# A change to a kernel

A Trainium2 kernel in raw Bass. Each change is traced through the code before it is run; then its result is given, and at the end why.

## The inputs

From the reference program:

~~~python
D_MODEL = 1024
BATCH = 1
SEQ = 256
DEPTH = 1
HEAD_DIM = 64
ROPE_THETA = 10000.0
EPS = 1e-6
NEG_INF = -1e30
DIL_GROUPS = ((128, 1), (512, 4), (2048, 16))
N_DIL_GROUPS = 3
DIL_HEADS_PER_GROUP = 4
DIL_HEADS = N_DIL_GROUPS * DIL_HEADS_PER_GROUP
DIL_WIDTH = DIL_HEADS * HEAD_DIM
DIL_OUT = DIL_HEADS_PER_GROUP * HEAD_DIM
DIFF_HEADS = D_MODEL // (2 * HEAD_DIM)
DIFF_QK_WIDTH = DIFF_HEADS * 2 * HEAD_DIM
DIFF_V_WIDTH = DIFF_HEADS * 2 * HEAD_DIM
DIFF_Q_BLOCK = 128
N_BRANCHES = 2
GATE_WIDTH = N_BRANCHES * D_MODEL
IN_WIDTH = 3 * DIL_WIDTH + 2 * DIFF_QK_WIDTH + DIFF_V_WIDTH + GATE_WIDTH
IN_SPLITS = (DIL_WIDTH, 2 * DIL_WIDTH, 3 * DIL_WIDTH,
             3 * DIL_WIDTH + DIFF_QK_WIDTH,
             3 * DIL_WIDTH + 2 * DIFF_QK_WIDTH,
             3 * DIL_WIDTH + 2 * DIFF_QK_WIDTH + DIFF_V_WIDTH)
PEER_HEADS = 8
PEER_N_KEYS = 128
PEER_N_EXPERTS = PEER_N_KEYS * PEER_N_KEYS
PEER_TOPK = 16
PEER_QUERY_DIM = 256
PEER_CHUNK = 128
CHUNK = 64
def setup_inputs(seed=0):
    out = dict(first_inputs(seed))
    for name, value in second_inputs(seed + 1).items():
        if name != "x":
            out[name + "_2"] = value
    return out
def setup_inputs(seed=0):
    import zlib
    import numpy as np
    out = dict(_drawn_inputs(seed))
    spreads = {}
    factors = {'norm1_g': 4.375,
     'b_gate': 6.56,
     'qn_a': 7.009,
     'kn_a': 8.0,
     'qn_b': 7.135,
     'kn_b': 8.0,
     'lam_q1': 2.89,
     'lam_q2': 8.0,
     'lam_k2': 4.349,
     'subln_g': 4.967,
     'norm2_g': 2.798,
     'hgrn_norm_2': 3.943,
     'xattn_norm_2': 7.337,
     'mem_norm_2': 3.67,
     'b_group_2': 23.988,
     'b_expert_2': 45.721,
     'final_norm_2': 8.021,
     'ffn_norm_2': 7.932}
    for name, (base, spread) in spreads.items():
        noise = np.random.default_rng([zlib.crc32(name.encode()), seed]).standard_normal(out[name].shape)
        drawn = base * np.exp(spread * noise) if base else spread * noise
        out[name] = __import__('jax').numpy.asarray(drawn.astype(out[name].dtype))
    for name, factor in factors.items():
        out[name] = (out[name] * factor).astype(out[name].dtype)
    return out
~~~

## The kernel

This version passes the check below. Parts that the changes do not touch are left out, as marked.

~~~python
import concourse.bass as bass
from concourse import mybir
from contextlib import ExitStack
import math
P = 128
S = 256
TT = S // P
D = 1024
DC = D // P
HD = 64
A_SLOTS, A_GROUPS = 4, 3
A_HEADS = A_SLOTS * A_GROUPS
# ... lines 13 to 15 left out
A_W = A_HEADS * HD
B_HEADS = 8
QK_W = 2 * A_W + 2 * D
# ... lines 19 to 22 left out
QKT_FIRST, QKT_ALL = 8, QK_W // P // 4 * TT
QK_HEADS = QK_W // HD
# ... lines 25 to 105 left out
def hybrid_block_then_mixer_memory_moe_kernel(nc, io):
# ... lines 107 to 110 left out
    with ctx:
# ... lines 112 to 135 left out
        plo = sb("plo", [P, 2, 512], f32r)
        ident = sb("ident", [P, P])
        iota = sb("iota", [P, S])
        SM = sb("SM", [P, 288])
        with nc.sbuf_tensor("BIG", [P, 16384], f32) as big_tensor:
            BIG = big_tensor
        whi_b = sb("whi_b", [P, 2, UW], f32r)
        wlo_b = sb("wlo_b", [P, 2, UW], f32r)
        whi_c = sb("whi_c", [P, 2, UW], f32r)
        wlo_c = sb("wlo_c", [P, 2, UW], f32r)
        ps = ctx.enter_context(nc.psum_tensor("ps", [P, 8, 512], f32))
        used_cols = [0]
        def col(n):
            used_cols[0] += n
            return SM[:, used_cols[0] - n:used_cols[0]]
        pidx = col(1)
        pidx_i = col(1).bitcast(i32)
        cT, siluc = col(DC), col(DC)
        sumsq, meansq, std, rstd = col(TT), col(TT), col(TT), col(TT)
        half_sq = col(2 * TT)
        pos_i, pos = col(TT).bitcast(i32), col(TT)
        lam2, lam = col(2), col(1)
        a_nmax, a_sum, a_rec = col(2), col(2), col(2)
        b_max, b_sum, b_rec = col(8), col(8), col(16)
        qk_stat = col(2 * QK_HEADS)
        ob_stat = col(TT * B_HEADS)
        conv_w = col(12)
        lb2, lb, omlb = col(2 * RH), col(RH), col(RH)
        warm = col(1)
        x_max, x_sum, x_rec = col(TT * XH), col(TT * XH), col(TT * XH)
        r_stat = col(8 * TT)
        big = BIG[:, :]
        mid = MID[:, :]
        mod = MOD[:, :].rearrange("p (m d) -> p m d", m=6)
        sh1, sc1, g1, sh2, sc2, g2 = (mod[:, m, :] for m in range(6))
        ada_raw = [big[:, c * UW:(c + 1) * UW] for c in range(DC - 1)] + [mid[:, 0:UW]]
        ADA_LOADS = ((0, 1), (1, 2), (2, 4), (4, 6), (6, 7), (7, 8))
        ADA_BY_PE = (1, 3, 4, 6), (1, 3)
        silu_cols = mid[:, UW:UW + DC * P].rearrange("p (c n) -> p c n", c=DC)
        b_ada_row = MOD[0:1, 0:UW]
        ada_in = {c: k for k, (first, last) in enumerate(ADA_LOADS) for c in range(first, last)}
        def ada_landed(c, h):
            first, last = ADA_LOADS[ada_in[c]]
            return ada_loaded[ada_in[c]], 16 * (last - first) * (h + 1)
        def both_halves(rows, h):
            return rows.rearrange("p (k h n) -> p k h n", k=2, h=2)[:, :, h, :]
        first_shift, first_scale = ([ps[:, 6 * h + k, :] for h in range(2)] for k in range(2))
        first_rows = first_shift + first_scale
        ada_acc = [mid[:, 3072:3072 + UW], None, big[:, UW:UW + D]]
        mid_acc = big[:, 0:TT * IN_W].rearrange("p (t n) -> p t n", t=TT)[:, :, QK_W - 512:QK_W], big[:, 14848:15360]
        ADA_PE = (0, 512, D)
        first_w = MOD[:, UW:2 * UW]
        ones = big[:, 16128:16128 + P]
        proj = big[:, 0:TT * IN_W].rearrange("p (t n) -> p t n", t=TT)
        lam_vec = big[:, 14848:15104].rearrange("p (k d) -> p k d", k=4)
        qk_gain = big[:, 15104:15360].rearrange("p (k d) -> p k d", k=4)
        subln = col(1)
        inv_freq = big[:, 15488:15520]
        oa = big[:, 15520:15520 + TT * 256].rearrange("p (t n) -> p t n", t=TT)
        b_gate = mid[:, 4096:4096 + GL_W]
        gain = mid[:, 6144:7168]
        masks = MOD[:, 0:768]
        wrap, query_tok = MOD[:, 768:769], MOD[:, 769:770]
        v_class = H[:, :, 0:A_W]
        rope_c = MOD[:, 1024:1536].rearrange("p (t k d) -> p t k d", t=TT, k=4)
        rope_s = MOD[:, 1536:2048].rearrange("p (t k d) -> p t k d", t=TT, k=4)
        silu_wide = MOD[:, 1024:2048].rearrange("p (c n) -> p c n", c=DC)
        ROPES = ((0, 0, 24), (1, 0, 24), (0, 24, QK_HEADS), (1, 24, QK_HEADS))
        rots = [mid[:, at:at + (b - a) * HD].rearrange("p (h d) -> p h d", d=HD)
                for at, (_, a, b) in zip((0, 2048, 0, 2048), ROPES)]
        ang = mid[:, 6144:6208].rearrange("p (t d) -> p t d", t=TT)
        cos = mid[:, 6208:6272].rearrange("p (t d) -> p t d", t=TT)
        sin = mid[:, 6272:6336].rearrange("p (t d) -> p t d", t=TT)
        atmp = mid[:, 6336:6400].rearrange("p (t d) -> p t d", t=TT)
        key_i = mid[:, 6400:6656].bitcast(i32)
        mtmp_i = mid[:, 6656:6912].bitcast(i32)
        qkT = mid[:, 0:NQK * S].rearrange("p (b t) -> p b t", b=NQK)
        a_s = [big[:, i * 512:(i + 1) * 512] for i in range(2)]
        a_pT = [big[:, 1024 + i * 512:1536 + i * 512] for i in range(2)]
        def by_class(cols):
            return cols.rearrange("p c (a r) -> p c r a", r=CLASSES)
        def qkT_rows(b4, t):
            out, got = qkT[:, 4 * b4:4 * b4 + 4, :], ps[:, 4 + (TT * b4 + t) % 4, :].rearrange("p (b t) -> p b t", b=4)
            if 4 * b4 >= 2 * A_W // P:
                return out[:, :, t * P:(t + 1) * P], got
            n = P // CLASSES
            return out.rearrange("p b (r a) -> p b r a", r=CLASSES)[:, :, :, t * n:(t + 1) * n], by_class(got)
        b_p = [big[:, IN_W + i * 512:IN_W + (i + 1) * 512] for i in range(2)]
        b_p2 = [big[:, IN_W + 1024 + i * 512:IN_W + 1536 + i * 512] for i in range(2)]
        b_pT = [big[:, IN_W + 2048 + i * 512:IN_W + 2560 + i * 512] for i in range(2)]
        ob_sq = big[:, 15360:15488], big[:, 16256:16384]
        mixed = big[:, 0:2048].rearrange("p (t n) -> p t n", t=TT)
        shift_rows = mid[:, 4096:4096 + P]
        shift_spread = mid[:, 4224:4224 + D].rearrange("p (c n) -> p c n", c=DC)
        lin_tmp = [mid[:, i * 512:(i + 1) * 512] for i in range(2)]
        qT = big[:, 0:NHH * S].rearrange("p (b t) -> p b t", b=NHH)
        keysT = big[:, 4096:4096 + NHH * N_KEYS].rearrange("p (b n) -> p b n", b=NHH)
        score = [mid[:, t * 2048:(t + 1) * 2048] for t in range(TT)]
        cand = big[:, 0:PH * PAIRS].rearrange("p (h n) -> p h n", h=PH)
        pair_f = [big[:, 512 + i * P:640 + i * P] for i in range(3)] + [ps[:, 7, i * P:(i + 1) * P] for i in range(2)]
        top_v = [MOD[:, 2048 + t * 256:2304 + t * 256].rearrange("p (b k) -> p b k", b=NHH) for t in range(TT)]
        top_i = [MOD[:, 2560 + t * 256:2816 + t * 256].bitcast(u32).rearrange("p (b k) -> p b k", b=NHH)
                 for t in range(TT)]
        top_f = ps[:, 6, 2 * P:4 * P].rearrange("p (h s k) -> p h s k", h=PH, s=2)
        best_v = MOD[:, 3328:3456].rearrange("p (h k) -> p h k", h=PH)
        best_i = MOD[:, 3456:3584].bitcast(u32).rearrange("p (h k) -> p h k", h=PH)
        half_i = MOD[:, 3584:3712].bitcast(u32)
        quarter_i = big[:, 1024:1152].bitcast(u32)
        half_f = [ps[:, 6, i * P:(i + 1) * P] for i in range(2)]
        route = MOD[:, 0:768].rearrange("p (t q k) -> p t q k", t=TT, q=3)
        gate_e = [route[:, t, 2, :].rearrange("p (h k) -> p h k", h=PH) for t in range(TT)]
        gate_s, gate_r = ([MOD[:, 1792 + 16 * t + 8 * k:1800 + 16 * t + 8 * k] for t in range(TT)] for k in range(2))
        routeT = MOD[:, 1024:1792].rearrange("p (q t) -> p q t", q=3)
        G = big.rearrange("p (j t) -> p j t", t=S)
        one_a = [mid[:, i * 1024:(i + 1) * 1024].rearrange("p (t n) -> p t n", t=GT) for i in range(2)]
        one_b = [mid[:, 2048 + i * 1024:3072 + i * 1024].rearrange("p (t n) -> p t n", t=GT) for i in range(2)]
        g_stage = [a.rearrange("p (j t) -> p j t", t=GC)
                   for a in (H[:, :, :].rearrange("p t n -> p (t n)"), MOD[:, 2048:4096])]
        g_spill = nc.dram_tensor("g_spill", (S // GC, P, N_KEYS // 2, GC), f32).ap()
        act_s = [mid[:, 4096 + i * 512:4608 + i * 512] for i in range(2)]
        act_w = [mid[:, 5120 + i * 512:5632 + i * 512] for i in range(2)]
        early = act_w + act_s + [a[:, i * 512:(i + 1) * 512] for a in (gain, MOD[:, 4096:5120]) for i in range(2)]
        s_spill = nc.dram_tensor("s_spill", (EARLY - KEPT, P, 512), f32).ap()
        def early_bank(i):
            return 4 + i % 2 if i < FIRST - 2 else i % 2
        def early_in(i):
            return early[i] if i < KEPT else early[KEPT + i % 2]
        def early_out(i):
            return early[i] if i < KEPT else early[4 + (i + 2 - KEPT) % 4]
        mixT = big[:, 0:20 * S].rearrange("p (b t) -> p b t", b=20)
        conv_phi, conv_plo = (a[:, :, :].rearrange("p j (c t) -> p (j c) t", t=S) for a in (phi, plo))
        cb, cc, cx, hq, hz = (mixT[:, 4 * k:4 * k + 4, :] for k in range(5))
        hv = big[:, 5120:6144].rearrange("p (t n) -> p t n", t=TT)
        hg = big[:, 6144:7168].rearrange("p (t n) -> p t n", t=TT)
        conv_u = big[:, 7168:8192].rearrange("p (b t) -> p b t", b=4)
        conv_y = big[:, 8192:9216].rearrange("p (b t) -> p b t", b=4)
        sig = big[:, 9216:10240].rearrange("p (b t) -> p b t", b=4)
        dec = big[:, 10240:11264].rearrange("p (b t) -> p b t", b=4)
        rk = big[:, 11264:12288].rearrange("p (b t) -> p b t", b=4)
        lev_e = [big[:, 12288 + i * 1024:13312 + i * 1024].rearrange("p (b t) -> p b t", b=4) for i in range(2)]
        lev_q = big[:, 14336:15360].rearrange("p (b t) -> p b t", b=4)
        lev_k = big[:, 15360:16384].rearrange("p (b t) -> p b t", b=4)
        lmask = mid[:, 0:1024].rearrange("p (l t) -> p l t", l=8)
        rsc = mid[:, 2048:3072].rearrange("p (t h n) -> p t h n", t=TT, h=RH)
        rsc_x = mid[:, 3072:3584].rearrange("p (h n) -> p h n", h=RH)
        keep = mid[:, 3584:3840]
        lint = mid[:, 3840:3968].bitcast(i32)
        lsh = mid[:, 3968:4096].bitcast(i32)
        lup = mid[:, 4096:4224]
        hnorm = mid[:, 4608:5120]
        ro = mid[:, 5120:6144].rearrange("p (t n) -> p t n", t=TT)
        mem = MOD[:, 0:2048].rearrange("p (t n) -> p t n", t=TT)
        kT = MOD[:, 2048:4096].rearrange("p (b t) -> p b t", b=DC)
        vm = MOD[:, 4096:6144].rearrange("p (t n) -> p t n", t=TT)
        xqT = big[:, 0:2048].rearrange("p (b t) -> p b t", b=DC)
        x_p = [big[:, 2048 + h * 512:2560 + h * 512] for h in range(XH)]
        x_pT = [big[:, 4096 + h * 512:4608 + h * 512].rearrange("p (k t) -> p k t", k=TT) for h in range(XH)]
        wr = mid[:, 4608:4608 + DC * P].rearrange("p (c n) -> p c n", c=DC)
# ... lines 294 to 317 left out
        before = lup
# ... lines 319 to 334 left out
        dve_chain, act_chain = sem("dve_chain"), sem("act_chain")
# ... lines 336 to 350 left out
        a_scored, a_masked, a_prob, a_tr, a_trT, a_pv, a_out = (
            sem("a_scored"), sem("a_masked"), sem("a_prob"), sem("a_tr"), sem("a_trT"), sem("a_pv"), sem("a_out"))
# ... lines 353 to 443 left out
        def _(sp):
# ... lines 445 to 503 left out
            def load(m, unit):
                if m >= RAW_RING:
                    sp.wait_ge(m_lo, halves_before(m - RAW_RING, 1) + 1)
                elif m >= 4:
# ... lines 508 to 532 left out
        def _(pool):
            nc.gpsimd.iota(iota[:, :], [[1, S]], base=0, channel_multiplier=0,
                           allow_small_or_imprecise_dtypes=True).then_inc(consts_ready, 1)
            nc.gpsimd.iota(pidx, [[0, 1]], base=0, channel_multiplier=1,
# ... lines 537 to 603 left out
        def _(act):
# ... lines 605 to 610 left out
            def hi(u, off=0, at=None, at_off=None):
# ... lines 612 to 616 left out
                elif s >= 3:
# ... lines 618 to 624 left out
            def norm(j, src, ready, counts):
                if j:
                    act.wait_ge(consts_ready, 3)
                    nc.scalar.activation(warm, pidx, ACT.Sqrt)
# ... lines 629 to 634 left out
            def root_table():
                act.wait_ge(consts_ready, 3)
                nc.scalar.activation(warm, pidx, ACT.Sqrt)
            def half_square(j, t, h, src, ready, count):
# ... lines 639 to 647 left out
                nc.scalar.activation(std[:, t:t + 1], half_sq[:, 2 * t + 1:2 * t + 2], ACT.Sqrt, scale=1.0 / D,
                                     bias=meansq[:, t:t + 1]).then_inc(norm_std, 1)
            def tr_high(t, first=0, groups=None):
                for k in range(T_GROUPS[t]) if groups is None else groups:
# ... lines 652 to 658 left out
                    nc.scalar.activation(thi[:, chunks, tokens], ps[:, tr_bank(t, k), :].rearrange(
                        "p (c t) -> p c t", t=tokens.stop - tokens.start), ACT.Copy,
                        scale=subln if t == T_OB else 1.0).then_inc(tr_hi, 1)
# ... lines 662 to 674 left out
            hi(U_IN + 2, 0, in_at(2), 0)
            act.dma_start(lam_vec, io["lam"].partition_broadcast(P)).then_inc(rows_loaded, 16)
            act.dma_start(qk_gain, io["qk_gain"].partition_broadcast(P)).then_inc(rows_loaded, 16)
            act.dma_start(subln, io["subln"].rearrange("(p a) -> p a", a=1)).then_inc(rows_loaded, 16)
            act.dma_start(inv_freq, io["inv_freq"].partition_broadcast(P)).then_inc(rows_loaded, 16)
            act.dma_start(pos_i, io["positions"]).then_inc(rows_loaded, 16)
            def in_high(k):
                if k < U_PA - U_IN:
                    hi(U_IN + k, 0, in_at(k), 0)
            def in_out(b):
                w = 512 if b < IN_BLOCKS else 256
                if b == 11:
                    act.wait_ge(acc_free, 2 * b)
                for t in range(TT):
                    evac(2 * b + t, min(U_IN + max(2 * b + 1, 2), U_PA - 1), proj[:, t, 512 * b:512 * b + w], width=w)
            def in_block(b):
                if b > 1:
                    in_high(2 * b + 2)
                in_high(2 * b + 3)
                if b == 0:
                    in_high(4)
                in_out(b)
            def squares(k):
                t, a, b = ROPES[k]
                nc.scalar.activation(rots[k], proj[:, t, a * HD:b * HD].rearrange("p (h d) -> p h d", d=HD),
                                     ACT.Square).then_inc(qk_sq, 1)
            def roots(k):
                t, a, b = ROPES[k]
                stat = qk_stat[:, t * QK_HEADS + a:t * QK_HEADS + b]
                act.wait_ge(qk_ms, k + 1)
                nc.scalar.activation(stat, stat, ACT.Sqrt).then_inc(qk_std, 1)
            in_block(0)
            in_block(1)
            act.wait_ge(angles_ready, 1)
            nc.scalar.activation(sin, ang, ACT.Sin).then_inc(sincos_ready, 1)
            nc.scalar.activation(cos, atmp, ACT.Sin).then_inc(sincos_ready, 1)
            act.wait_ge(small_logs, 1)
            nc.scalar.activation(lam2, lam2, ACT.Exp).then_inc(small_exps, 1)
            in_block(2)
            act.wait_ge(acc_free, 2 * 3)
            squares(0)
            squares(1)
            in_block(3)
            roots(0)
            in_block(4)
            in_block(5)
            roots(1)
            in_block(6)
            act.wait_ge(acc_free, 2 * (QK_W // 512))
            act.wait_ge(rope_done, 1)
            squares(2)
            in_high(16)
            in_high(17)
            act.wait_ge(rope_done, 2)
            squares(3)
            roots(2)
            in_high(18)
            in_high(19)
            in_high(20)
            in_high(21)
            in_high(22)
            in_high(23)
            roots(3)
            in_block(11)
            in_block(12)
            in_block(13)
            act.wait_ge(acc_free, 2 * -(-(QK_W + GL_W) // 512))
            for t in range(TT):
                nc.scalar.activation(proj[:, t, GL0:GL0 + GL_W], proj[:, t, GL0:GL0 + GL_W],
                                     ACT.Sigmoid).then_inc(gate_ready, 1)
            in_block(14)
            def qkT_copy(g):
                act.wait_ge(qkT_done, g + 1)
                out, got = qkT_rows(g // TT, g % TT)
                nc.scalar.activation(out, got, ACT.Copy).then_inc(qkT_even, 1)
            def a_exp(i):
# ... lines 751 to 758 stand in the diff
            for i in range(A_SLOTS * TT):
                if i + 1 < A_SLOTS * TT:
                    a_exp(i + 1)
                act.wait_ge(a_tr, i + 1)
                nc.scalar.activation(a_pT[i % 2], ps[:, 4 + i % 2, :], ACT.Copy).then_inc(a_trT, 1)
            def b_copy(h):
                act.wait_ge(heads_tr, h + 1)
                nc.scalar.activation(b_pT[h % 2], ps[:, 4, :], ACT.Copy).then_inc(heads_trT, 1)
            def b_exp(h):
                act.wait_ge(b_bias, h + 1)
                if h >= 2:
                    act.wait_ge(heads_tr, h - 1)
                for t in range(TT):
                    for m in range(2):
                        k = 4 * (h % 2) + 2 * m + t
                        nc.scalar.activation((b_p, b_p2)[m][h % 2][:, t * S:(t + 1) * S],
                                             ps[:, 2 * (h % 2) + m, t * S:(t + 1) * S], ACT.Exp,
                                             bias=b_max[:, k:k + 1], scale=HD ** -0.5,
                                             accum_out=b_sum[:, k:k + 1]).then_inc(heads_prob, 1)
            def b_rows(h):
                act.wait_ge(b_pv, h + 1)
                for t in range(TT):
                    got, r = ps[:, 5, t * P:(t + 1) * P], b_rec[:, 4 * (h % 4) + t:4 * (h % 4) + t + 1]
                    nc.scalar.activation(H[:, t, h * P:(h + 1) * P], got, ACT.Copy, scale=r).then_inc(b_out, 1)
                    k = t * B_HEADS + h
                    if h:
                        act.wait_ge(b_out, 2 * TT * (h - 1) + 2 * (t + 1))
                    nc.scalar.activation(ob_sq[t], got, ACT.Square, scale=r, accum_out=ob_stat[:, k:k + 1]).then_inc(b_out, 1)
            b_exp(0)
            b_exp(1)
            for h in range(B_HEADS):
                b_copy(h)
                if h:
                    b_rows(h - 1)
                if h + 2 < B_HEADS:
                    b_exp(h + 2)
            hi(U_PA)
            b_rows(B_HEADS - 1)
            tr_high(T_OA)
            root_table()
            act.wait_ge(ob_ms, 1)
            nc.scalar.activation(ob_stat, ob_stat, ACT.Sqrt).then_inc(ob_std, 1)
            hi(U_PB)
            tr_high(T_OB)
            hi(U_PA + 2)
            hi(U_PB + 2)
            hi(U_PB + 3)
            used(U_PB + 2)
            tr_high(T_MIXED, groups=(0, 1))
            hi(U_WO)
            hi(U_WO + 1)
            tr_high(T_MIXED, groups=(2, 3))
            hi(U_WO + 2)
            hi(U_WO + 3)
            for t in range(TT):
                half_square(1, t, 0, X, x_ready, t + 1)
            hi(U_WQ)
            root_table()
            for t in range(TT):
                half_square(1, t, 1, X, x_ready, 2 + t + 1)
            tr_high(T_H2)
            hi(U_WQ + 1)
            hi(U_WQ + 2)
            hi(U_WQ + 3)
            def head_scores(h):
                act.wait_ge(keys_scored, h + 1)
                nc.scalar.activation(mid[:, 0:TT * 2048].rearrange("p (t n) -> p t n", t=TT)[:, :, 256 * h:256 * (h + 1)],
                                     ps[:, n_scores(h) % 4, :].rearrange("p (t n) -> p t n", t=TT), ACT.Copy
                                     ).then_inc(acc_free, 1)
            for h in range(PH):
                evac(n_query(h), U_WQ + h, qT[:, 2 * h:2 * h + 2, :].rearrange("p b t -> p (b t)"))
                hi(U_WQ + h + 4)
                if h:
                    head_scores(h - 1)
            head_scores(PH - 1)
            def kept_exps():
                for t in range(TT):
                    act.wait_ge(gate_shift, t + 1)
                    nc.scalar.activation(gate_e[t], gate_e[t], ACT.Exp).then_inc(gate_exp, 1)
# ... lines 838 to 846 left out
            for i in range(FIRST - 1):
# ... lines 848 to 854 left out
                elif i >= FIRST - 2:
# ... lines 856 to 909 left out
            for u in range(MIX_T):
                hi(U_MIX + u + 2)
                evac(N_MT + u, U_MIX + u, mixT[:, 2 * u:2 * u + 2, :].rearrange("p b t -> p (b t)"))
                if u == 1:
                    act.wait_ge(small_logs, 2)
                    nc.scalar.activation(lb, lb, ACT.Exp).then_inc(small_exps, 1)
# ... lines 916 to 919 left out
            nc.scalar.activation(rk, hz, ACT.Sigmoid, scale=-1.0).then_inc(z_sig, 1)
# ... lines 921 to 926 left out
            def level_exp(l):
# ... lines 928 to 930 left out
                nc.scalar.activation(lev_e[l % 2], lev_e[l % 2], ACT.Exp, scale=-1.0).then_inc(lev_exp, 1)
# ... lines 932 to 943 left out
            def memory(u):
                if u < 4:
                    evac(N_K + u, U_KV + u, kT[:, 2 * u:2 * u + 2, :].rearrange("p b t -> p (b t)"))
                elif u % 2:
# ... lines 948 to 977 left out
            def x_exp(h):
                act.wait_ge(x_bias, h + 1)
                for t in range(TT):
                    k = TT * h + t
                    nc.scalar.activation(x_p[h][:, t * S:(t + 1) * S], ps[:, 4 + h, t * S:(t + 1) * S], ACT.Exp,
                                         bias=x_max[:, k:k + 1], scale=XD ** -0.5, accum_out=x_sum[:, k:k + 1]
# ... lines 984 to 1046 left out
            nc.scalar.activation(r_prob, r_log, ACT.Exp).then_inc(small_exps, 1)
# ... lines 1048 to 1090 left out
        def _(dve):
# ... lines 1092 to 1224 left out
            mark(nc.vector.tensor_copy(pidx_i, pidx))
# ... lines 1226 to 1249 left out
            mark(nc.vector.tensor_scalar(wrap, pidx, float(P // 2), 1.0 - S, ALU.is_ge, ALU.mult))
            settle()
            mark(nc.vector.scalar_tensor_tensor(query_tok, pidx, float(CLASSES), wrap, ALU.mult, ALU.add))
# ... lines 1253 to 1271 left out
            hf32 = HD // 2
            for t in range(TT):
                lo_in(6 + t)
                for k in range(4):
                    g_lo, g_hi = qk_gain[:, k, 0:hf32], qk_gain[:, k, hf32:HD]
                    mark(nc.vector.tensor_tensor(rope_c[:, t, k, 0:hf32], cos[:, t, :], g_lo, ALU.mult))
                    mark(nc.vector.tensor_tensor(rope_c[:, t, k, hf32:HD], cos[:, t, :], g_hi, ALU.mult))
                    mark(nc.vector.scalar_tensor_tensor(rope_s[:, t, k, 0:hf32], sin[:, t, :], -1.0, g_hi,
                                                        ALU.mult, ALU.mult))
                    mark(nc.vector.tensor_tensor(rope_s[:, t, k, hf32:HD], sin[:, t, :], g_lo, ALU.mult))
# ... lines 1282 to 1291 left out
            def qk_rows(k):
                t, a, b = ROPES[k]
                return proj[:, t, a * HD:b * HD].rearrange("p (h d) -> p h d", d=HD)
# ... lines 1295 to 1297 left out
            def qk_means(k):
# ... lines 1299 to 1302 left out
                nc.vector.tensor_scalar(stat, stat, 1.0 / HD, EPS, ALU.mult, ALU.add).then_inc(qk_ms, 1)
            def qk_normed(k):
# ... lines 1305 to 1308 left out
                mark(nc.vector.tensor_tensor(rows, rows, stat.unsqueeze(2).broadcast_to([P, rows.shape[1], HD]), ALU.mult))
# ... lines 1310 to 1317 left out
            def qk_cosine(k):
                rows = qk_rows(k)
                settle()
                for n, a, b in qk_kinds(k):
                    table = rope_c[:, ROPES[k][0], n, :].unsqueeze(1).broadcast_to([P, b - a, HD])
                    mark(nc.vector.tensor_tensor(rows[:, a:b, :], rows[:, a:b, :], table, ALU.mult))
            def qk_roped(k):
                rows = qk_rows(k)
                settle()
                nc.vector.tensor_tensor(rows, rows, rots[k], ALU.add).then_inc(rope_done, 1)
            def gate_out(b):
                if b == 7:
                    dve.wait_ge(b_late_loaded, 2 * 16)
                    dve.wait_ge(acc_free, 2 * b)
                cols = slice(512 * b, 512 * (b + 1))
                used(U_IN + 2 * b + 1)
                for t in range(TT):
                    nc.vector.tensor_tensor(proj[:, t, cols], ps[:, (2 * b + t) % 4, :],
                                            b_gate[:, 512 * b - GL0:512 * (b + 1) - GL0], ALU.add).then_inc(acc_free, 1)
            lo_in(8)
            qk_means(0)
            lo_in(9)
            qk_normed(0)
            lo_in(10)
            qk_turned(0)
            lo_in(11)
            qk_cosine(0)
            lo_in(12)
            qk_roped(0)
            qk_means(1)
            lo_in(13)
            qk_normed(1)
            lo_in(14)
            qk_turned(1)
            lo_in(15)
            qk_cosine(1)
            lo_in(16)
            qk_roped(1)
            lo_in(17)
            gate_out(7)
            qk_means(2)
            lo_in(18)
            qk_normed(2)
            lo_in(19)
            gate_out(8)
            qk_turned(2)
            lo_in(20)
            qk_cosine(2)
            lo_in(21)
            gate_out(9)
            qk_roped(2)
            lo_in(22)
            qk_means(3)
            lo_in(23)
            gate_out(10)
            qk_normed(3)
            lo_in(24)
            qk_turned(3)
            lo_in(25)
            qk_cosine(3)
            lo_in(26)
            qk_roped(3)
            lo_in(27)
            lo_in(28)
            nc.vector.tensor_copy(silu_wide, siluc.unsqueeze(2).broadcast_to([P, DC, P])).then_inc(silu_spread, 1)
            def qkT_copy(g):
                dve.wait_ge(qkT_done, g + 1)
                out, got = qkT_rows(g // TT, g % TT)
                nc.vector.tensor_copy(out, got).then_inc(qkT_odd, 1)
            def a_mask(i):
                t, b = i // A_SLOTS, i % 2
                dve.wait_ge(a_scored, i + 1)
                mark(nc.vector.scalar_tensor_tensor(a_s[b], ps[:, 2 * b, :], -(HD ** -0.5), masks[:, t * S:t * S + 512],
                                                    ALU.mult, ALU.add))
                settle()
                nc.vector.tensor_reduce(a_nmax[:, b:b + 1], a_s[b], axis=AX.X, op=ALU.min).then_inc(a_masked, 1)
            def a_inverse(i):
                b = i % 2
                dve.wait_ge(a_tr, i + 1)
                if i >= 2:
                    dve.wait_ge(a_out, i - 1)
                mark(nc.vector.reciprocal(a_rec[:, b:b + 1], a_sum[:, b:b + 1]))
            def a_rows(i):
# ... lines 1401 to 1407 stand in the diff
                dve.wait_ge(heads_scored, h + 1)
                mark(nc.vector.tensor_reduce(b_max[:, 4 * b:4 * b + 4],
                                             ps[:, 2 * b:2 * b + 2, :].rearrange("p m (t n) -> p (m t) n", t=TT),
                                             axis=AX.X, op=ALU.max))
                settle()
                nc.vector.tensor_scalar(b_max[:, 4 * b:4 * b + 4], b_max[:, 4 * b:4 * b + 4], -(HD ** -0.5), None,
                                        ALU.mult).then_inc(b_bias, 1)
            n_a = A_SLOTS * TT
            for g in range(1, QKT_FIRST, 2):
                qkT_copy(g)
            a_mask(0)
            for g in range(QKT_FIRST + 1, QKT_ALL, 2):
                qkT_copy(g)
            a_mask(1)
            for i in range(n_a):
                a_inverse(i)
                ada_sum(DC + i)
                if i + 2 < n_a:
                    a_mask(i + 2)
                if i:
                    a_rows(i - 1)
                if i + 2 >= n_a:
                    b_maxima(i + 2 - n_a)
            a_rows(n_a - 1)
            def b_weights(h):
                b = h % 2
                r = b_rec[:, 4 * (h % 4):4 * (h % 4) + 4]
                if h >= 4:
                    dve.wait_ge(b_out, 2 * TT * (h - 3))
                dve.wait_ge(heads_prob, 4 * (h + 1))
                mark(nc.vector.reciprocal(r, b_sum[:, 4 * b:4 * b + 4]))
                settle()
                mark(nc.vector.scalar_tensor_tensor(r[:, 2:4], b_sum[:, 4 * b:4 * b + 2], lam, r[:, 2:4],
                                                    ALU.mult, ALU.mult))
                settle()
                for t in range(TT):
                    nc.vector.scalar_tensor_tensor(b_p[b][:, t * S:(t + 1) * S], b_p2[b][:, t * S:(t + 1) * S],
                                                   r[:, 2 + t:3 + t], b_p[b][:, t * S:(t + 1) * S],
                                                   ALU.mult, ALU.add).then_inc(b_mix, 1)
            for h in range(B_HEADS):
                b_weights(h)
                if h == 0:
                    dve.wait_ge(b_late_loaded, 2 * 16)
                    ada_out((4,), (7,), ada_used, DC)
                if h + 2 < B_HEADS:
                    b_maxima(h + 2)
                ada_sum(2 * DC + h)
            ada_out((8, 9), (6, 7), ada_used, 2 * DC)
            lo(U_PA)
            tr_low(T_OA)
            dve.wait_ge(b_out, 2 * TT * B_HEADS)
            nc.vector.tensor_scalar(ob_stat, ob_stat, 1.0 / P, EPS, ALU.mult, ALU.add).then_inc(ob_ms, 1)
            ada_out((5, 6, 7), (6, 7, 5), ada_full, 3)
            dve.wait_ge(ob_std, 1)
            mark(nc.vector.reciprocal(ob_stat, ob_stat))
            settle()
            for t in range(TT):
                rows = H[:, t, :].rearrange("p (h d) -> p h d", d=P)
                stat = ob_stat[:, t * B_HEADS:(t + 1) * B_HEADS]
                nc.vector.tensor_tensor(rows, rows, stat.unsqueeze(2).broadcast_to([P, B_HEADS, P]), ALU.mult
                                        ).then_inc(rows_ready, 1)
            lo(U_PB)
            ada_out((10, 11), (6, 7), ada_full, 4)
            def group(n, u, t, h, mul, out, first, last_sem, total=None, ended=None):
                if ended is not None and t == 0:
                    dve.wait_ge(tile_done, ended)
                else:
                    used(u)
                cols = slice(h * 512, (h + 1) * 512)
                if first:
                    ins = nc.vector.tensor_tensor(out[:, t, cols], ps[:, n % 4, :], mul, ALU.mult)
                    ins.then_inc(acc_free, 1)
                    return
                settle()
                nc.vector.tensor_tensor(lin_tmp[n % 2], ps[:, n % 4, :], mul, ALU.mult).then_inc(acc_free, 1)
                dve.wait_ge(acc_free, n + 1)
# ... lines 1484 to 1613 left out
            for n in range(S // GT):
# ... lines 1615 to 1617 left out
                elif n and n % 2 == 0:
# ... lines 1619 to 1701 left out
            mark(nc.vector.tensor_scalar(lup, iota[:, 0:P], pidx, None, ALU.is_gt))
# ... lines 1703 to 2047 left out
            mark(nc.vector.tensor_scalar(dest_T, ps[:, 4, 0:S], pidx, None, ALU.subtract))
# ... lines 2049 to 2100 left out
        def _(pe):
# ... lines 2102 to 2113 left out
            def transposes(t, src, groups=None):
                if t == T_OA:
                    pe.wait_ge(a_out, A_SLOTS * TT)
                for k in range(T_GROUPS[t]) if groups is None else groups:
# ... lines 2118 to 2123 left out
                    elif t == T_MEM:
                        pe.wait_ge(rows_ready, ROWS[t])
                    elif t == T_YB:
# ... lines 2127 to 2151 left out
            def rows_part(n, u, k, t, off=0, uoff=0, at=None, source=rows_of, stage=None, ends=False):
# ... lines 2153 to 2167 left out
                elif ends and k == 1:
# ... lines 2169 to 2221 left out
                last.then_inc(ada_full, 1)
            for c in ADA_BY_PE[0]:
                first_ada(0, c)
            first_spread(0)
            first_ada(1, ADA_BY_PE[1][0])
            def first_rows_part(t):
                rows = slice(t * P, (t + 1) * P)
                pe.wait_ge(raw_loaded[0], 16)
                pe.wait_ge(h1_copied, t + 1)
                for c in range(4):
                    last = nc.tensor.matmul(ps[:, t, :], h2T[:, c, rows], first_w[:, c * 512:(c + 1) * 512],
                                            start=c == 0, stop=False)
                if t == TT - 1:
                    last.then_inc(unit_used, 1)
            pe.wait_ge(consts_ready, 3)
            transposes(T_H1, H, (0, 1))
            first_rows_part(0)
            first_rows_part(1)
            first_ada(1, ADA_BY_PE[1][1])
            first_spread(1)
            for t in range(TT):
                pe.wait_ge(tr_lo, t + 1)
                rows_part(2, U_IN + 1, 0, t, at=in_at(1))
            transposes(T_H1, H, (2, 3))
            for t in range(TT):
                pe.wait_ge(tr_lo, 3 + t)
                rows_part(0, U_IN + 1, 1, t, at=in_at(1))
            for t in range(TT):
                rows_part(2, U_IN + 2, 1, t, at=in_at(2))
            with pe.Fori(0, (IN_BLOCKS - 2) // 2) as i:
                for b in range(2, 4):
                    block_rows(2 * b, U_IN + 2 * b, 4 * i, 4 * i, in_at(2 * b))
            u = U_PA - 1
            arrived(in_at(u - U_IN))
            for t in range(TT):
                n = N_PA - 2 + t
                free_bank(n)
                for c in range(DC):
                    rows = slice(t * P, (t + 1) * P)
                    cols = slice(c * 256, (c + 1) * 256)
                    last = mm3(ps[:, n % 4, 0:256], thi[:, c, rows], tlo[:, c, rows], whi[:, u % 2, cols],
                               wlo[:, u % 2, cols], c == 0, c == DC - 1)
            last.then_inc(unit_used, 1)
            pe.wait_ge(rope_done, len(ROPES))
            pe.wait_ge(acc_free, 2 * -(-(QK_W + GL_W) // 512))
            def qkT_transposes(g):
                t, b4 = g % TT, g // TT
                if g >= 4:
                    pe.wait_ge(qkT_odd if g % 2 else qkT_even, g // 2 - 1)
                for b in range(4):
                    last = nc.tensor.transpose(ps[:, 4 + g % 4, b * P:(b + 1) * P],
                                               proj[:, t, (4 * b4 + b) * P:(4 * b4 + b + 1) * P], ident[:, :])
                last.then_inc(qkT_done, 1)
            def a_groups(t):
                return (0, 1, 2) if t == 0 else (1, 2, 0)
            def a_scores(i):
                t, h, b = i // A_SLOTS, i % A_SLOTS, i % 2
                if i >= 2:
                    pe.wait_ge(a_masked, i - 1)
                rows, at = slice(t * P, (t + 1) * P), 0
                for g in a_groups(t):
                    hd = g * A_SLOTS + h
                    part = slice(HD * (hd % 2), HD * (hd % 2) + HD)
                    keys = rows if g else slice(0, S)
                    n = keys.stop - keys.start
                    last = nc.tensor.matmul(ps[:, 2 * b, at:at + n], qkT[part, hd // 2, rows],
                                            qkT[part, 6 + hd // 2, keys], start=True, stop=True)
                    at += n
                last.then_inc(a_scored, 1)
            def a_transposes(i):
                b = i % 2
                pe.wait_ge(a_prob, i + 1)
                if i >= 2:
                    pe.wait_ge(a_trT, i - 1)
                for k in range(4):
                    last = nc.tensor.transpose(ps[:, 4 + b, k * P:(k + 1) * P], a_s[b][:, k * P:(k + 1) * P], ident[:, :])
# ... lines 2298 to 2311 stand in the diff
                if h >= 2:
                    pe.wait_ge(heads_prob, 4 * (h - 1))
                else:
                    pe.wait_ge(a_masked, n_a - 1 + h)
                for t in range(TT):
                    for m in range(2):
                        part = slice(HD * m, HD * m + HD)
                        last = nc.tensor.matmul(ps[:, 2 * (h % 2) + m, t * S:(t + 1) * S],
                                                qkT[part, 12 + h, t * P:(t + 1) * P],
                                                qkT[part, 20 + h, :], start=True, stop=True)
                last.then_inc(heads_scored, 1)
            n_a = A_SLOTS * TT
            for g in range(QKT_FIRST):
                qkT_transposes(g)
            pe.wait_ge(qkT_even, 2 * A_W // P // 4)
            pe.wait_ge(qkT_odd, 2 * A_W // P // 4)
            a_scores(0)
            a_scores(1)
            for g in range(QKT_FIRST, QKT_ALL):
                qkT_transposes(g)
            pe.wait_ge(qkT_even, QKT_ALL // 2)
            pe.wait_ge(qkT_odd, QKT_ALL // 2)
            pe.wait_ge(silu_spread, 1)
            ada_half(1, 0)
            for i in range(n_a):
                a_transposes(i)
                if i + 2 < n_a:
                    a_scores(i + 2)
                else:
                    b_scores(i + 2 - n_a)
                if i:
                    a_values(i - 1)
                if i + 1 < DC:
                    ada_half(1, i + 1)
            a_values(n_a - 1)
            def b_transposes(h):
                pe.wait_ge(b_mix, TT * (h + 1))
                if h:
                    pe.wait_ge(heads_trT, h)
                else:
                    pe.wait_ge(a_trT, n_a)
                for t in range(TT):
                    for k in range(2):
                        last = nc.tensor.transpose(ps[:, 4, (2 * t + k) * P:(2 * t + k + 1) * P],
                                                   b_p[h % 2][:, t * S + k * P:t * S + (k + 1) * P], ident[:, :])
                last.then_inc(heads_tr, 1)
            def b_values(h):
                if h:
                    pe.wait_ge(b_out, 2 * TT * h)
                else:
                    pe.wait_ge(a_out, n_a)
                pe.wait_ge(heads_trT, h + 1)
                for t in range(TT):
                    for k in range(2):
                        last = nc.tensor.matmul(ps[:, 5, t * P:(t + 1) * P],
                                                b_pT[h % 2][:, (2 * t + k) * P:(2 * t + k + 1) * P],
                                                proj[:, k, V0 + A_W + h * P:V0 + A_W + (h + 1) * P],
                                                start=k == 0, stop=k == 1)
                last.then_inc(b_pv, 1)
            for h in range(B_HEADS):
                if h + 2 < B_HEADS:
                    b_scores(h + 2)
                b_transposes(h)
                if h:
                    b_values(h - 1)
                else:
                    pe.wait_ge(a_out, n_a)
                    pe.wait_ge(ada_free, 1)
                ada_half(2, h)
            b_values(B_HEADS - 1)
            pe.wait_ge(heads_trT, B_HEADS)
            transposes(T_OA, oa)
            pe.wait_ge(ada_free, 3)
            ada_rest(1, (6, 7, 5))
            split_rows(T_OA)
            arrived(U_PA)
            for n in range(4):
                t, h = n // 2, n % 2
                free_bank(N_PA + n)
                for c in range(2):
                    cols = slice(c * D + h * 512, c * D + (h + 1) * 512)
                    rows = slice(t * P, (t + 1) * P)
                    last = mm3(ps[:, (N_PA + n) % 4, :], thi[:, c, rows], tlo[:, c, rows], whi[:, U_PA % 2, cols],
# ... lines 2395 to 2515 left out
            for l in range(LEVELS + 2):
# ... lines 2517 to 2532 left out
                elif 4 <= l < 8:
# ... lines 2534 to 2753 left out
def kernel(**inputs):
# ... lines 2755 to 2759 left out
    arrays = {
# ... lines 2761 to 2768 left out
        "inv_freq": (1.0 / (10000.0 ** (np.arange(0, HD, 2, dtype=np.float32) / HD))).astype(np.float32),
# ... lines 2770 to 2786 left out
~~~

## The check

Each version is built for the chip and then run in the instruction-level simulator with its race detector on. The run must end, and the outputs must be finite and agree with the reference within bounds. A version can fail by a data race, a semaphore race, a deadlock, NaN or inf, wrong values, a read of memory that it has not written, or a refusal by the build. The simulator fills memory that was never written with NaN and refuses most reads of bytes that still belong to an earlier tile.

## Change 1, to the kernel above

~~~diff
--- before.py
+++ after.py
@@ -751,8 +751,10 @@
                 act.wait_ge(a_masked, i + 1)
                 nc.scalar.activation(a_s[i % 2], a_s[i % 2], ACT.Exp, bias=a_nmax[:, i % 2:i % 2 + 1], scale=-1.0,
                                      accum_out=a_sum[:, i % 2:i % 2 + 1]).then_inc(a_prob, 1)
-            for g in range(0, QKT_FIRST + 2, 2):
+            for g in range(0, QKT_FIRST, 2):
                 qkT_copy(g)
+            nc.scalar.activation(warm, pidx, ACT.Exp, scale=0.0)
+            qkT_copy(QKT_FIRST)
             a_exp(0)
             for g in range(QKT_FIRST + 2, QKT_ALL, 2):
                 qkT_copy(g)
@@ -1401,7 +1403,7 @@
                 t, h, b = i // A_SLOTS, i % A_SLOTS, i % 2
                 dve.wait_ge(a_pv, i + 1)
                 settle()
-                nc.vector.tensor_scalar(oa[:, t, h * HD:(h + 1) * HD], ps[:, 6, 0:HD], a_rec[:, b:b + 1], None,
+                nc.vector.tensor_scalar(oa[:, t, h * HD:(h + 1) * HD], ps[:, 6, b * HD:(b + 1) * HD], a_rec[:, b:b + 1], None,
                                         ALU.mult).then_inc(a_out, 1)
             def b_maxima(h):
                 b = h % 2
@@ -2298,14 +2300,14 @@
                 last.then_inc(a_tr, 1)
             def a_values(i):
                 t, h, b = i // A_SLOTS, i % A_SLOTS, i % 2
-                if i:
-                    pe.wait_ge(a_out, i)
-                else:
+                if i >= 2:
+                    pe.wait_ge(a_out, i - 1)
+                elif i == 0:
                     pe.wait_ge(v_moved, 16 * CLASSES * TT)
                 pe.wait_ge(a_trT, i + 1)
                 for k, (g, keys) in enumerate((g, keys) for g in a_groups(t) for keys in ((t,) if g else range(TT))):
                     hd = g * A_SLOTS + h
-                    last = nc.tensor.matmul(ps[:, 6, 0:HD], a_pT[b][:, k * P:(k + 1) * P],
+                    last = nc.tensor.matmul(ps[:, 6, b * HD:(b + 1) * HD], a_pT[b][:, k * P:(k + 1) * P],
                                             v_class[:, keys, hd * HD:(hd + 1) * HD], start=k == 0, stop=k == 3)
                 last.then_inc(a_pv, 1)
             def b_scores(h):
~~~

### Trace

1. The diff, hunk by hunk.
 - ACT, before `a_exp(0)`: `range(0, QKT_FIRST + 2, 2)` becomes `range(0, QKT_FIRST, 2)`, then a new `activation(warm, pidx, ACT.Exp, scale=0.0)`, then `qkT_copy(QKT_FIRST)`. Touches `warm`, `pidx`, `qkT_even`.
 - DVE, `a_rows`: the read moves from `ps[:, 6, 0:HD]` to `ps[:, 6, b * HD:(b + 1) * HD]`; bank 6, `a_out`.
 - PE, `a_values`, wait: `a_out >= i` for `i >= 1` becomes `a_out >= i - 1` for `i >= 2`; `i == 0` keeps `v_moved`; `i == 1` has no `a_out` wait.
 - PE, `a_values`, output: `ps[:, 6, b * HD:(b + 1) * HD]`, bank 6 still.

2. Copy counts on ACT. `QK_W` is 2*768 + 2048 = 3584, so `QKT_ALL` is 3584 // 128 // 4 * 2 = 14, and `QKT_FIRST` is 8. The old loop did g = 0, 2, 4, 6, 8; the new one does 0, 2, 4, 6, the warm-up, 8. The following loop does 10, 12. `qkT_even` reaches 7 as before, and PE waits `QKT_ALL // 2` = 7. The order of increments is unchanged, so this closes.

3. Is the warm-up legal and are its bytes written? `warm` and `pidx` are `col(1)` of SBUF, both fp32 [P, 1]; `Exp` is used elsewhere on ACT. `pidx` comes from the Pool iota. `root_table` reads it after `act.wait_ge(consts_ready, 3)`, but whether that ran on ACT before this point depends partly on left-out calls. The printed evidence of an order: `a_exp` and the copies come after `qkT_done`, and PE issues those transposes after its own `pe.wait_ge(consts_ready, 3)`. Since `qkT_copy(6)` waits `qkT_done >= 7`, ACT follows the constants. The value is exp(0) = 1 and no printed line reads `warm`. The other printed writers of `warm` are on ACT too, and the earlier ones are known complete: `qkT_copy(6)` waits `qkT_done >= 7`, which PE raises after its own wait `qkT_even >= 2` on ACT's later copies. It closes; the effect is an earlier table load.

4. Columns and values. i = 0 uses columns 0:64, i = 1 uses 64:128, i = 2 uses 0:64, i = 7 uses 64:128. Writer and reader both use b = i % 2, so a row reads what its own matmuls made. All stay inside the bank's 512 fp32.

5. Does `start=k == 0` of i = 1 destroy i = 0? It clears bits over the whole bank and quadrants, not data (the Trainium skill's PSUM page). Group i = 0 ended at k == 3 before i = 1 starts, because PE matmuls run in program order, and nothing accumulates onto it later. The sums therefore stay right; this question closes.

6. Reuse of the same columns. i = 2 overwrites 0:64 after `a_out >= 1`, meaning `a_rows(0)` is done; i = 7 waits `a_out >= 6`, meaning `a_rows(5)` is done. Each column pair is protected against its own previous reader.

7. Is `a_rows(i - 1)` still ordered against `a_values(i)`, which is in the same bank? Take i = 1.
 - PE, loop trip 1: `a_transposes(1)`, `a_scores(3)`, `a_values(0)` with `a_pv` = 1, `ada_half(1, 2)`. Trip 2: `a_transposes(2)`, `a_scores(4)`, `a_values(1)`.
 - DVE, trip 1: `a_inverse(1)`, `ada_sum(9)`, `a_mask(3)`, then `a_rows(0)`, waiting `a_pv >= 1` and raising `a_out` to 1. Trip 2: `a_inverse(2)`, `ada_sum(10)`, `a_mask(4)`, `a_rows(1)`.
 - Waits of PE before `a_values(1)`: `a_prob >= 3` (from `a_mask(2)`, DVE trip 0), `a_trT >= 1`, `a_masked >= 3` for `a_scores(4)` (again `a_mask(2)`), `a_trT >= 2`. None needs DVE past trip 0.
 - `a_rows(0)` sits in DVE trip 1. No printed wait makes PE wait for it.

8. Could the left-out `ada_half` supply the order? PE issues `ada_half(1, 2)` before `a_values(1)`. Its body is left out; a wait there could point at an `ada_sum`. `ada_sum(DC + 1)` is issued on DVE in trip 1 ahead of `a_mask(3)` and `a_rows(0)`, so its completion cannot imply the row is done. `ada_sum(DC + 2)`, in trip 2 behind `a_rows(0)`, would give the order, but no printed wait makes PE wait for it before `a_values(1)`. So the seen structure gives no order.

9. A middle trip, i = 4. Before it, in PE trip 5: `a_transposes(5)` needs `a_prob >= 6`, from `a_mask(5)` in DVE trip 3; `a_scores(7)` needs `a_masked >= 6`, again trip 3; `a_values(4)` waits `a_out >= 3` and `a_trT >= 5`. `a_rows(3)` is in DVE trip 4 and brings `a_out` to 4. Unordered.

10. The last, i = 7, is issued after the loop. It waits `a_out >= 6` and `a_trT >= 8`. `a_rows(6)` brings `a_out` to 7 and is issued in DVE trip 7 after `a_inverse(7)`, whose `a_tr >= 8` comes before `a_values(6)` on PE. `b_scores(1)` in PE trip 7 waits `a_masked >= 8`, from `a_mask(7)` in DVE trip 5. Again nothing reaches `a_rows(6)`.

11. What the missing order means. `a_values(i)` writes all 128 partitions of bank 6 while `a_rows(i - 1)` may read the same partitions of bank 6. Disjoint columns do not help: the Trainium skill's PSUM page says a TensorE write and a VectorE read in one bank and quadrant collide at different addresses too, raise an error and can corrupt the read. Formerly `pe.wait_ge(a_out, i)` kept them apart. Two halves of one bank are not two buffers for a pair of engines.

12. Remaining places. `a_rec` is still guarded by `a_out >= i - 1` in `a_inverse`. `a_pT[b]` is rewritten after `a_tr >= i + 1`, issued on PE behind `a_values(i - 2)`. `a_out` still reaches 8 for `b_values(0)`, `ada_half(2, 0)` and `transposes(T_OA, oa)`. The weaker waits cannot form a cycle. `a_out` has a single incrementer on DVE, so no semaphore race.

13. Weighing. Values, counts, the warm-up and column reuse close. What remains is bank 6, written by PE and read by DVE with no order from i = 1 on. The forecast is a data race in the form of a PSUM bank conflict, first between `a_values(1)` and `a_rows(0)`. The doubt left is whether the detector compares by bank or only by bytes.

Verdict before the run: it fails with a data race (chance of passing: 10 in 100).

### Result

The version failed with a data race.

~~~text
PsumBankConflict: PSUM bank conflict (core 0): DVE READ(ps) and the earlier PE WRITE(ps) both use PSUM bank 6, partitions 0-31, and nothing orders them: the earlier instruction is PE instruction #834 and engine DVE is only synchronized with PE instructions through #822.
Prior Instruction I-6316 :  PE Matmult out=[dt.float32@ps_set+3136:[[4096, 128], [1, 64]]] in=[dt.float32@H_set+576:[[2048, 128], [1, 64]], dt.float32@BIG_set+1920:[[16384, 128], [1, 128]]] start_tensor_calc=False stop_tensor_calc=True tile_size=(128, 128) tile_position=(0, 0)  update:S[a_pv]++1
Current Instruction I-3409 : DVE TensorScalarPtr wait:S[dve_chain]>=118 out=[dt.float32@BIG_set+15520:[[16384, 128], [1, 64]]] in=[dt.float32@ps_set+3072:[[4096, 128], [1, 64]], dt.float32@SM_set+41:[[288, 128], [1, 1]]] op0=AluOpType.mult reverse0=False op1=AluOpType.bypass reverse1=False apply_transpose=False is_tensor_scalar_addr=False is_scalar_tensor_tensor=False is_tensor_tensor_scan=False negate_second_output=False  update:S[a_out]++1
~~~

## Trying a fix

Steps 7 and 11 found it. PE instruction #834, out `ps_set+3136`, is the last matmul of `a_values(1)`, in bank 6 at column 64. The DVE read at `ps_set+3072`, out `BIG_set+15520`, is `a_rows(0)`. DVE is synchronized with PE only through #822.

~~~diff
--- before.py
+++ after.py
@@ -1404,5 +1404,6 @@
                 dve.wait_ge(a_pv, i + 1)
                 settle()
-                nc.vector.tensor_scalar(oa[:, t, h * HD:(h + 1) * HD], ps[:, 6, b * HD:(b + 1) * HD], a_rec[:, b:b + 1], None,
+                bank = 3 if b and i + 1 < A_SLOTS * TT else 6
+                nc.vector.tensor_scalar(oa[:, t, h * HD:(h + 1) * HD], ps[:, bank, 0:HD], a_rec[:, b:b + 1], None,
                                         ALU.mult).then_inc(a_out, 1)
             def b_maxima(h):
@@ -2302,11 +2303,12 @@
                 t, h, b = i // A_SLOTS, i % A_SLOTS, i % 2
                 if i >= 2:
-                    pe.wait_ge(a_out, i - 1)
+                    pe.wait_ge(a_out, i if i + 1 == A_SLOTS * TT else i - 1)
                 elif i == 0:
                     pe.wait_ge(v_moved, 16 * CLASSES * TT)
                 pe.wait_ge(a_trT, i + 1)
+                bank = 3 if b and i + 1 < A_SLOTS * TT else 6
                 for k, (g, keys) in enumerate((g, keys) for g in a_groups(t) for keys in ((t,) if g else range(TT))):
                     hd = g * A_SLOTS + h
-                    last = nc.tensor.matmul(ps[:, 6, b * HD:(b + 1) * HD], a_pT[b][:, k * P:(k + 1) * P],
+                    last = nc.tensor.matmul(ps[:, bank, 0:HD], a_pT[b][:, k * P:(k + 1) * P],
                                             v_class[:, keys, hd * HD:(hd + 1) * HD], start=k == 0, stop=k == 3)
                 last.then_inc(a_pv, 1)
@@ -2316,4 +2318,6 @@
                 else:
                     pe.wait_ge(a_masked, n_a - 1 + h)
+                    if h:
+                        pe.wait_ge(a_out, n_a - 2)
                 for t in range(TT):
                     for m in range(2):
~~~

Neighbouring rows now use banks 6 and 3. `b_scores(1)` fills bank 3 before `a_values(7)`, so it waits `a_out >= 6`, and row 7 returns to bank 6 behind `a_out >= 7`. Both counts come from rows whose matmuls PE issued earlier, so no cycle appears. The main risk is a left-out `ada_half` or `ada_sum` using bank 3; the printed `ada_out((4,), (7,), ada_used, DC)` makes bank 7 likely. Success is probable. Chance of passing: 88 in 100.

The patched version passed the check.

The run confirms that banks 3 and 6 with these waits pass the check; the patched version was not run on a chip. The patch cures the fault. It gives up two overlaps. `a_values(7)` waits for `a_rows(6)`, since rows 6 and 7 both use bank 6. `b_scores(1)` now also waits for `a_rows(5)`, which sharing bank 3 requires. That the left-out `ada_half` and `ada_sum` keep off bank 3 was a guess; the pass shows only that they make no unordered use of it that the check could find. No hunk was tested alone.

## Why change 1 failed

The deciding rule, quoted in step 11 and applied by the check, is that two engines in one bank and quadrant, with nothing to order them, conflict even at disjoint columns. Before the change `pe.wait_ge(a_out, i)` kept each row's read ahead of the next row's matmuls; `b * HD` moved columns, not banks. By that rule a chip is harmed when the accesses overlap in time: it raises an error, and the read can be wrong (not run).

The trace in hindsight. The forecast was right. Step 7 decided it, with step 11 supplying the bank rule. The recount agrees on `QKT_ALL` 14, `a_prob >= 3` from `a_mask(2)` in DVE trip 0, `a_masked >= 8` for `b_scores(1)`, and `a_out` 4 after `a_rows(3)`. Step 8 rested on the left-out bodies of `ada_half` and `ada_sum`; the first run settles that they gave no order for this pair. Step 13's doubt is settled too: the detector compares by bank and partitions. Steps 9 and 10, the later trips, were not reached separately by the failing run; the patched version, which orders or separates them as well, passed.

To carry over. When a PSUM accumulator is double-buffered by relaxing the wait on its reader, check that the two halves lie in different banks, or at least in different 32-partition quadrants, not merely in different columns, and that every new bank's other users are ordered too.
